# A change to a kernel

A Trainium2 kernel in Tile for eight cores. Each change is traced through the code before it is run; then its result is given, and at the end why.

## The inputs

From the reference program:

~~~python
D_MODEL = 1024
BATCH = 1
SEQ = 512
DEPTH = 1
D_MIX = D_MODEL
D_ATTN = D_MIX // 2
N_ATTN_HEADS = 8
HEAD_DIM = D_ATTN // N_ATTN_HEADS
D_CONV = D_MIX - D_ATTN
CONV_WIDTH = 31
Q_BLOCK = 128
D_IN_PROJ = 3 * D_ATTN + N_ATTN_HEADS + 2 * D_CONV
N_KEYS = 128
N_EXPERTS = N_KEYS * N_KEYS
PEER_HEADS = 8
PEER_QUERY_DIM = 256
PEER_HALF = PEER_QUERY_DIM // 2
PEER_TOPK = 16
PEER_CHUNK = 128
D_PLE = 256
EPS = 1e-6
LN_EPS = 1e-5
kernel_name = "hymba_fox_conformer_peer_layer"
_drawn_inputs = setup_float32
def setup_float32(seed: int = 0) -> dict:
    key = jax.random.key(0)
    ks = jax.random.split(key, 24)
    f32 = jnp.float32
    nrm = lambda k, shape, sc: jax.random.normal(k, shape, f32) * sc
    gain = lambda k, shape: 1.0 + 0.05 * jax.random.normal(k, shape, f32)
    L = DEPTH
    return {
        "x": nrm(ks[0], (BATCH, SEQ, D_MODEL), 1.0),
        "p": nrm(ks[1], (DEPTH, BATCH, SEQ, D_PLE), 1.0),
        "ln_mix": gain(ks[2], (L, D_MODEL)),
        "w_in": nrm(ks[3], (L, D_MODEL, D_IN_PROJ), D_MODEL ** -0.5),
        "b_fgate": 2.0 + 0.5 * jax.random.normal(ks[4], (L, N_ATTN_HEADS), f32),
        "q_norm": gain(ks[5], (L, HEAD_DIM)),
        "k_norm": gain(ks[6], (L, HEAD_DIM)),
        "conv_w": nrm(ks[7], (L, CONV_WIDTH, 1, D_CONV), CONV_WIDTH ** -0.5),
        "conv_b": nrm(ks[8], (L, D_CONV), 0.02),
        "conv_ln_g": gain(ks[9], (L, D_CONV)),
        "conv_ln_b": nrm(ks[10], (L, D_CONV), 0.02),
        "attn_out_norm": gain(ks[11], (L, D_ATTN)),
        "conv_out_norm": gain(ks[12], (L, D_CONV)),
        "w_out": nrm(ks[13], (L, D_MIX, D_MODEL), D_MIX ** -0.5),
        "ln_ffn": gain(ks[14], (L, D_MODEL)),
        "w_peer_q": nrm(ks[15], (L, D_MODEL, PEER_HEADS * PEER_QUERY_DIM), D_MODEL ** -0.5),
        "sub_keys1": nrm(ks[16], (L, N_KEYS, PEER_HALF), PEER_HALF ** -0.5),
        "sub_keys2": nrm(ks[17], (L, N_KEYS, PEER_HALF), PEER_HALF ** -0.5),
        "expert_u": nrm(ks[18], (L, N_EXPERTS, D_MODEL), D_MODEL ** -0.5),
        "expert_v": nrm(ks[19], (L, N_EXPERTS, D_MODEL), PEER_HEADS ** -0.5),
        "ln_pl": gain(ks[20], (L, D_MODEL)),
        "w_pl_gate": nrm(ks[21], (L, D_MODEL, D_MODEL), D_MODEL ** -0.5),
        "w_pl_proj": nrm(ks[22], (L, D_PLE, D_MODEL), D_PLE ** -0.5),
    }
def setup_float32(seed=0):
    import zlib
    import numpy as np
    out = dict(_drawn_inputs(seed))
    spreads = {}
    factors = {'conv_ln_b': 3.472, 'ln_pl': 8.0}
    for name, (base, spread) in spreads.items():
        noise = np.random.default_rng([zlib.crc32(name.encode()), seed]).standard_normal(out[name].shape)
        drawn = base * np.exp(spread * noise) if base else spread * noise
        out[name] = __import__('jax').numpy.asarray(drawn.astype(out[name].dtype))
    for name, factor in factors.items():
        out[name] = (out[name] * factor).astype(out[name].dtype)
    return out
def setup_inputs():
    return {k: jnp.asarray(v).astype(jnp.bfloat16) for k, v in setup_float32(0).items()}
~~~

## The kernel

This version passes the check below.

~~~python
import numpy as np
import ml_dtypes
import concourse.bass as bass
import concourse.tile as tile
from concourse import mybir
F32 = mybir.dt.float32
BF = mybir.dt.bfloat16
I32 = mybir.dt.int32
AF = mybir.ActivationFunctionType
OP = mybir.AluOpType
AX = mybir.AxisListType
PSUM = bass.MemoryType.PSUM
GROUPS = [list(range(8))]
ALL = ("core_a", "core_b", "hbm")
def input_shard_spec():
    return {
        "b_fgate": (None, ALL),
        "conv_w": (None, None, None, ALL),
        "conv_b": (None, ALL),
        "expert_u": (None, ALL, None),
        "expert_v": (None, ALL, None),
    }
def bc(ap, axis, n):
    u = ap.unsqueeze(axis)
    shape = list(u.shape)
    shape[axis] = n
    return u.to_broadcast(shape)
SEGS = [(0, 1, 16, 0), (1, 1, 8, 16), (2, 2, 5, 24), (4, 4, 3, 34), (8, 8, 1, 46)]
NC_ = 54
LIFE = {'hgb': (1, 1.5), 'xm': (0, 1), 'w': (0, 1), 'wsq': (0, 1), 'wgc': (0, 1), 'yac': (0, 1), 'yna': (0, 1), 'ync': (0, 1), 's2': (0, 1), 'yT2': (1, 1), 'kn': (0, 1), 'xT0': (0, 0), 'xT1': (0, 0), 'cwr': (0, 0), 'cst': (0, 1), 'g24': (0, 0), 'gcol': (0, 5), 'nr': (0, 0), 'sq64': (0, 0), 'gmix_b': (0, 0), 'gmix': (0, 0), 'qkg': (0, 0), 'bfg': (0, 0), 'cwb': (0, 0), 'cbias_b': (0, 0), 'cbias': (0, 0), 'xT': (0, 0), 'win': (0, 0), 'xsq': (0, 0), 'zf': (0, 0), 'ms': (0, 0), 'r': (0, 0), 'sqk': (0, 0), 'ssk': (0, 0), 'epq': (0, 0), 'qkn': (0, 0), 'qt0': (0, 0), 'qkgain': (0, 0), 'vn': (0, 0), 'fl': (0, 0), 'bff': (0, 0), 'fa': (0, 0), 'lf': (0, 0), 'Fn': (0, 0), 'ag': (0, 0), 'eg': (0, 0), 'ud': (0, 0), 'qaT': (0, 0), 'kaT': (0, 0), 'uT': (0, 0), 'cwf': (0, 0), 'dw': (0, 0), 'cvT': (0, 0), 'ysend': (0, 1), 'gains': (0, 1), 'yrecv': (1, 1), 'sq': (1, 1), 'st': (0, 1), 'mo': (0, 1), 'ra': (0, 1), 'mu2': (0, 1), 'yn': (1, 1), 't0': (0, 1), 'e0': (0, 1), 'ta': (1, 1), 'rcv': (0, 1), 'hsq': (1, 1), 'rb': (1, 1.5), 'hg': (1, 1.5), 'wo': (0, 1), 'xo': (0, 1), 'po': (0, 4), 'wp': (2, 4), 'yT': (1, 1), 'pT2': (0, 0), 'xn': (1, 1.5), 'wq': (0, 1.5), 'UT': (0, 3), 'xall': (1, 3), 'k12T': (0, 5), 'qT': (1.5, 5), 'iotam': (0, 5), 'iota_i': (0, 5), 'cit': (0, 5), 'ha': (2, 5), 'vv': (2, 5), 'wg': (2, 5), 'precv': (3.5, 5), 'oall': (5, 5), 'h2p': (3.5, 5), 'h2T': (3.5, 5), 'h2g': (3.5, 5), 'h2s': (3.5, 5), 'r2': (3.5, 5), 'th': (3.5, 5), 'osend': (3.5, 5), 'hT': (1, 5), 'hnat': (1, 5), 'pph': (1, 5), 'xg': (0, 0), 'gsend0': (2, 4), 'gsend1': (2, 4), 'gall0': (2, 4), 'gall1': (2, 5), 'pe0': (0, 0), 'pe1': (0, 0), 'pe2': (0, 0), 'pe3': (0, 0), 'pT0': (0, 0), 'pT1': (0, 0), 'pT2_': (0, 0), 'pT3': (0, 0), 'nm': (0, 0), 'sm': (0, 0), 'rc': (0, 0), 'sqc': (0, 1), 'sqa': (0, 1), 'rv': (0, 1), 's1': (0, 1), 'ysa': (0, 1), 'ysc': (0, 1), 'yrc': (0, 1), 'yra': (0, 1), 'arrived': (1, 5), 'ppT': (4, 4), 'oall0': (4.5, 5), 'oall1': (4.5, 5)}
def kernel(tc: tile.TileContext, ins: dict, outs: list) -> None:
    nc = tc.nc
    V, S, G, T, D = nc.vector, nc.scalar, nc.gpsimd, nc.tensor, nc.sync
    out = outs[0]
    ET = mybir.EngineType
    order = tc.manual_schedule(engines={ET.PE, ET.DVE, ET.Activation, ET.SP})
    order.__enter__()
    pid = G.partition_id()
    pid_s = S.partition_id()
    def after(inst, dep):
        tc.add_manual_dep(inst.ins, dep.ins.name,
                          mybir.DependencyInfo(mybir.DependencyClass.Sync, mybir.DependencyReason.DATA), reason="order")
        return inst
    def behind(inst, dep):
        tc.add_manual_dep(inst.ins, dep.ins.name,
                          mybir.DependencyInfo(mybir.DependencyClass.NoSync, mybir.DependencyReason.DATA), reason="order")
        return inst
    sb = tc.alloc_tile_pool(name="sb", bufs=1)
    wk = tc.alloc_tile_pool(name="wk", bufs=2)
    wk1 = tc.alloc_tile_pool(name="wk1", bufs=1)
    pa = tc.alloc_tile_pool(name="pa", bufs=4, space=PSUM)
    pb = tc.alloc_tile_pool(name="pb", bufs=4, space=PSUM)
    placed = []
    def t_(shape, dt, name, a=None, b=None):
        a, b = LIFE.get(name, (0, 5)) if a is None else (a, b)
        size = int(np.prod(shape[1:])) * (4 if dt in (F32, I32) else 2)
        size = -(-size // 64) * 64
        off = 0
        for lo, hi in sorted((lo, hi) for lo, hi, pa_, pb_ in placed if pa_ <= b and a <= pb_):
            if off + size <= lo:
                break
            off = max(off, hi)
        placed.append((off, off + size, a, b))
        return sb.tile(list(shape), dt, name=name, offset=off)
    def PA(shape=(128, 512), dt=F32):
        return pa.tile(list(shape), dt, name="pa_t", tag="pa")
    def PB(shape=(128, 512), dt=F32):
        return pb.tile(list(shape), dt, name="pb_t", tag="pb")
    p_ = np.arange(128)
    csa = np.concatenate([np.eye(128), np.concatenate([np.eye(64), np.eye(64)], 0)], 1).astype(ml_dtypes.bfloat16)
    cols = []
    cols.append(np.where(p_[None, :] > p_[:, None], -1e30, 0.0))
    selj = np.zeros((128, 4, 64))
    for j in range(4):
        for p in range(128):
            selj[p, j, j * 16 + p % 16] = 1
    cols.append(selj.reshape(128, 256))
    cols.append(np.broadcast_to(np.repeat(np.arange(16), 16)[None, :], (128, 256)))
    fold = np.zeros((128, 2, 4, 16))
    for p in range(128):
        fold[p, (p // 16) % 2, p // 32, p % 16] = 1
    cols.append(fold.reshape(128, 128))
    cbf = np.concatenate(cols, 1).astype(ml_dtypes.bfloat16)
    cf = np.concatenate([
        (p_[None, :] >= p_[:, None]) * 1.0,
        np.ones((128, 128)),
        (p_[None, :] % 16 == p_[:, None] % 16) * 1.0,
    ], 1).astype(np.float32)
    code = np.zeros(NC_, np.int32)
    for a0, na, nb, off in SEGS:
        for a in range(na):
            for b in range(nb):
                code[off + a * nb + b] = (a0 + a) * 16 + b
    ci = np.broadcast_to(np.tile(code, 2)[None], (128, 2 * NC_)).astype(np.int32)
    ca_d = nc.inline_tensor(csa, name="cst_a")
    cb_d = nc.inline_tensor(cbf, name="cst_bf")
    cf_d = nc.inline_tensor(cf, name="cst_f")
    ci_d = nc.inline_tensor(np.ascontiguousarray(ci), name="cst_i")
    x = ins["x"][0]
    xT0 = t_((128, 8, 256), BF, "xT0")
    xT1 = [t_((128, 8, 128), BF, "xT1%d" % i, 0, 0) for i in range(2)]
    D.dma_start_transpose(xT0[:], x[0:256, :])
    cst = t_((128, 192), BF, "cst")
    g24 = t_((24, 128), BF, "g24")
    cwr = t_((16, 128), BF, "cwr")
    V.memset(cwr[:], 0.0)
    S.dma_start(g24[0:8, :], ins["ln_mix"][0].rearrange("(c p) -> c p", p=128))
    S.dma_start(cst[:], ca_d[:, :])
    S.dma_start(g24[8:16, :], ins["ln_ffn"][0].rearrange("(c p) -> c p", p=128))
    S.dma_start(g24[16:24, :], ins["ln_pl"][0].rearrange("(c p) -> c p", p=128))
    cw_d = ins["conv_w"][0, :, 0, :]
    S.dma_start(cwr[0:15, :], cw_d[0:30, :].rearrange("(m a) c -> m (a c)", a=2))
    S.dma_start(cwr[15:16, 0:64], cw_d[30:31, :])
    S.preload_act_table_set("natural_log_exp_and_others")
    ident = cst[:, 0:128]
    i2s = cst[:, 128:192]
    win = t_((128, 8, 321), BF, "win")
    w_in = ins["w_in"][0].rearrange("(c p) n -> p c n", p=128)
    wl = []
    with nc.allow_non_contiguous_dma(reason="one gate column"):
        wl.append(G.dma_start(win[:, :, 320:321], w_in[:, :, bass.ds(pid + 1536, 1)]))
    for n, base in enumerate([0, 512, 1024, 1544, 2056]):
        eng, p = (S, pid_s) if n in (1, 3) else (G, pid)
        wl.append(eng.dma_start(win[:, :, n * 64:(n + 1) * 64], w_in[:, :, bass.ds(p * 64 + base, 64)]))
    after(D.dma_start_transpose(xT1[0][:], x[256:384, :]), wl[2])
    xt1 = D.dma_start_transpose(xT1[1][:], x[384:512, :])
    cb = t_(cbf.shape, BF, "cb")
    neg = cb[:, 0:128]
    selj_t = cb[:, 128:384].rearrange("p (j m) -> p j m", j=4)
    iota16 = cb[:, 384:640].rearrange("p (j k) -> p j k", j=16)
    foldm = cb[:, 640:768].rearrange("p (a m) -> p a m", a=2)
    bfg = t_((128, 1), BF, "bfg")
    G.dma_start(bfg[:], ins["b_fgate"][0].partition_broadcast(128))
    qkg = t_((128, 2, 64), BF, "qkg")
    G.dma_start(qkg[:, 0, :], ins["q_norm"][0].partition_broadcast(128))
    G.dma_start(qkg[:, 1, :], ins["k_norm"][0].partition_broadcast(128))
    cft = t_(cf.shape, F32, "cft")
    G.dma_start(cft[:], cf_d[:, :])
    tri, ones_f, selm = cft[:, 0:128], cft[:, 128:256], cft[:, 256:384]
    with nc.allow_non_contiguous_dma(reason="conv bias"):
        cbias_b = t_((64, 1), BF, "cbias_b")
        G.dma_start(cbias_b[:], ins["conv_b"].rearrange("a c -> c a"))
    xo = t_((64, 1024), BF, "xo")
    po = t_((64, 256), BF, "po")
    pin = ins["p"][0, 0]
    G.dma_start(xo[:], x.rearrange("(l s) n -> l s n", s=8)[:, bass.ds(pid, 1), :])
    G.dma_start(po[:], pin.rearrange("(l s) n -> l s n", s=8)[:, bass.ds(pid, 1), :])
    UT = t_((128, 8, 2048), BF, "UT")
    eu = ins["expert_u"][0]
    k12T = t_((128, 2, 128), BF, "k12T")
    iota_i = t_((128, 4, 128), I32, "iota_i")
    G.iota(iota_i[:], [[0, 4], [1, 128]], base=0, channel_multiplier=0)
    iotam = t_((128, 128, 16), BF, "iotam")
    G.iota(iotam[:], [[1, 128], [0, 16]], base=0, channel_multiplier=0, allow_small_or_imprecise_dtypes=True)
    wq = t_((128, 8, 2048), BF, "wq")
    wq_d = ins["w_peer_q"][0].rearrange("(c p) n -> p c n", p=128)
    def warm(n):
        wps = PB((128, 512))
        for _ in range(n):
            T.matmul(wps[:], wsc[:, 0:128], wsc[:], start=True, stop=True)
    wsc = t_((128, 512), BF, "wsc")
    V.memset(wsc[:], 0.0)
    ones_b = t_((128, 128), BF, "ones_b")
    V.memset(ones_b[:], 1.0)
    warm(5)
    eps6 = t_((128, 1), F32, "eps6")
    V.memset(eps6[:], 1e-6)
    eps6x4 = t_((128, 1), F32, "eps6x4")
    V.memset(eps6x4[:], 4e-6)
    mhalf = t_((128, 1), F32, "mhalf")
    V.memset(mhalf[:], -0.5)
    one = t_((128, 1), F32, "one")
    V.memset(one[:], 1.0)
    uT = t_((128, 544), BF, "uT")
    V.memset(uT[:], 0.0)
    qkn = t_((128, 4, 2, 72), BF, "qkn")
    V.memset(qkn[:, :, 0, 64:67], 1.0)
    lf = t_((128, 2, 4), F32, "lf")
    V.memset(lf[:, 1, :], 0.0)
    gps0 = PB((128, 24), BF)
    T.transpose(gps0[:], g24[:], ident[0:24, 0:24])
    gcol = t_((128, 24), F32, "gcol")
    V.tensor_copy(gcol[:], gps0[:])
    gmix, gffn, gpl = gcol[:, 0:8], gcol[:, 8:16], gcol[:, 16:24]
    warm(3)
    cwp = PB((128, 16), BF)
    T.transpose(cwp[:], cwr[:], ident[0:16, 0:16])
    warm(5)
    xg = t_((128, 8, 512), BF, "xg")
    xsq = t_((128, 8, 512), BF, "xsq")
    ssk = t_((128, 4, 2), F32, "ssk")
    sq64 = t_((128, 64), F32, "sq64")
    rs_ps = PB((128, 4))
    def x_in(xT, hs, k):
        for c in range(8):
            V.tensor_scalar(xg[:, c, hs], xT[:, c, :], gmix[:, c:c + 1], None, OP.mult)
        S.activation(xsq[:, 0:k, hs], xT[:, 0:k, :], AF.Square)
        V.tensor_tensor(xsq[:, k:8, hs], xT[:, k:8, :], xT[:, k:8, :], OP.mult)
    def sums(i):
        for c in range(8):
            T.matmul(rs_ps[:, i:i + 1], xsq[:, c, i * 128:(i + 1) * 128], ones_b[:, 0:1], start=(c == 0), stop=(c == 7))
    def z_mm(i):
        zp = PA((128, 321))
        for c in range(8):
            T.matmul(zp[:], xg[:, c, i * 128:(i + 1) * 128], win[:, c, :], start=(c == 0), stop=(c == 7))
        return zp
    ms = t_((128, 4), F32, "ms")
    r = t_((128, 4), F32, "r")
    nr = t_((128, 4), F32, "nr")
    epq = t_((128, 4), F32, "epq")
    fl = t_((128, 4), F32, "fl")
    fa = t_((128, 4), F32, "fa")
    eg = t_((128, 4, 64), F32, "eg")
    ud = t_((128, 4, 64), BF, "ud")
    vn = t_((128, 4, 64), BF, "vn")
    Fn = t_((128, 4), F32, "Fn")
    zps = {}
    def p_rms(h):
        hc = slice(2 * h, 2 * h + 2)
        V.tensor_scalar(ms[:, hc], rs_ps[:, hc], 1.0 / 1024, 1e-6, OP.mult, OP.add)
        V.tensor_scalar(epq[:, hc], ms[:, hc], 64e-6, None, OP.mult)
        S.activation(r[:, hc], ms[:, hc], AF.Ln)
        S.activation(r[:, hc], r[:, hc], AF.Exp, scale=-0.5)
        V.tensor_scalar(nr[:, hc], r[:, hc], -1.0, None, OP.mult)
    def p_sq(i):
        S.activation(sq64[:], zps[i][:, 0:64], AF.Square, accum_out=ssk[:, i, 0:1])
        S.activation(sq64[:], zps[i][:, 64:128], AF.Square, accum_out=ssk[:, i, 1:2])
    def p_eg(i):
        V.tensor_scalar(eg[:, i, :], zps[i][:, 256:320], nr[:, i:i + 1], 40.0, OP.mult, OP.min)
    def p_f(i):
        V.tensor_scalar(fl[:, i:i + 1], zps[i][:, 320:321], r[:, i:i + 1], bff[:, 0:1], OP.mult, OP.add)
    def p_sig(h):
        e = eg[:, 2 * h:2 * h + 2, :]
        S.activation(e, e, AF.Exp)
        S.activation(e, e, AF.Ln, bias=one[:])
        S.activation(e, e, AF.Exp, scale=-1.0)
    def p_fa():
        V.scalar_tensor_tensor(fa[:], fl[:], -1.0, fl[:], OP.mult, OP.min)
        S.activation(fa[:], fa[:], AF.Exp)
        S.activation(fa[:], fa[:], AF.Ln, bias=one[:])
        V.tensor_scalar(fl[:], fl[:], 0.0, None, OP.min)
    def p_ssk():
        V.tensor_tensor(ssk[:], ssk[:], bc(epq[:], 2, 2), OP.add)
        S.activation(ssk[:], ssk[:], AF.Ln, scale=1.0 / 64)
        S.activation(ssk[:], ssk[:], AF.Exp, scale=-0.5)
    def p_lf():
        V.tensor_tensor(lf[:, 0, :], fl[:], fa[:], OP.subtract)
        for i in range(1, 4):
            V.tensor_tensor(lf[:, 1, i:i + 1], lf[:, 1, i - 1:i], lf[:, 0, i - 1:i], OP.add)
    def p_cum():
        F_ps = PB((128, 4))
        T.matmul(F_ps[:], tri, lf[:, 0, :], start=True, stop=False)
        T.matmul(F_ps[:], ones_f, lf[:, 1, :], start=False, stop=True)
        return F_ps
    def p_u(i):
        V.scalar_tensor_tensor(ud[:, i, :], zps[i][:, 192:256], r[:, i:i + 1], eg[:, i, :], OP.mult, OP.mult)
    def p_q(i):
        V.scalar_tensor_tensor(qkn[:, i, 0, 0:64], zps[i][:, 0:64], ssk[:, i, 0:1], qkgain[:], OP.mult, OP.mult)
    def p_k(i):
        S.activation(qkn[:, i, 1, 0:64], zps[i][:, 64:128], AF.Copy, scale=ssk[:, i, 1:2])
    def p_v(i):
        S.activation(vn[:, i, :], zps[i][:, 128:192], AF.Copy, scale=r[:, i:i + 1])
    def p_F(F_ps):
        V.tensor_scalar(Fn[:], F_ps[:], -1.0, None, OP.mult)
        V.tensor_copy(qkn[:, :, 1, 64], Fn[:])
        V.tensor_copy(ysc[:], sps["y"][:])
        V.tensor_tensor(Fn[:], Fn[:], qkn[:, :, 1, 64], OP.subtract)
        p_q(0)
        V.tensor_copy(qkn[:, :, 1, 65], Fn[:])
        p_q(1)
        V.tensor_tensor(Fn[:], Fn[:], qkn[:, :, 1, 65], OP.subtract)
        p_q(3)
        V.tensor_copy(qkn[:, :, 1, 66], Fn[:])
        p_q(2)
    qaTs = [t_((67, 256), BF, "qaT%d" % h, 0, 0) for h in range(2)]
    kaT = t_((67, 512), BF, "kaT")
    def tr_qk(which, i0, i1):
        tp = PB((128, 512), BF)
        for i in range(i0, i1):
            T.transpose(tp[0:67, i * 128:(i + 1) * 128], qkn[:, i, which, 0:67], ident)
        return tp
    def tr_u(h):
        tps = [PB((128, 256)) for _ in range(2)]
        for i in range(2):
            for a in range(2):
                T.matmul(tps[a][64 * a:64 * a + 64, i * 128:(i + 1) * 128], ud[:, 2 * h + i, :], ident,
                         start=(i == 0), stop=(i == 1))
        V.tensor_copy(uT[0:64, 30 + 256 * h:286 + 256 * h], tps[0][0:64, :])
        S.activation(uT[64:128, 29 + 256 * h:285 + 256 * h], tps[1][64:128, :], AF.Copy)
    ysa = t_((128, 4, 64), BF, "ysa")
    ysc = t_((128, 4, 64), BF, "ysc")
    pes = [t_((128, 512), BF, "pe%d" % i) for i in range(4)]
    pTs = [t_((128, 512), BF, "pT%d" % i) for i in range(4)]
    nm = t_((128, 4), F32, "nm")
    sm = t_((128, 4), F32, "sm")
    rc = t_((128, 4), F32, "rc")
    cvT = t_((128, 512), BF, "cvT")
    dw = t_((128, 16, 64), BF, "dw")
    sps = {}
    def conv(h):
        sps["c", h] = PB((128, 256))
        for m in range(0, 16, 2):
            for a in range(2):
                T.matmul(sps["c", h][64 * a:64 * a + 64, :], dw[:, m + a, :],
                         uT[:, 2 * (m + a) + 256 * h:2 * (m + a) + 256 * h + 256], start=(m == 0), stop=(m == 14))
    def conv_out(h):
        S.activation(cvT[:, 256 * h:256 * h + 256], sps["c", h][:], AF.Identity, bias=cbias[:])
    def conv_tr():
        tc_ = PB((128, 4, 64))
        for i in range(4):
            T.matmul(tc_[:, i, :], cvT[:, i * 128:(i + 1) * 128], i2s, start=True, stop=True)
        sps["y"] = tc_
    def a_mm(i):
        W = (i + 1) * 128
        sps[i] = PA((128, 512))
        T.matmul(sps[i][:, 0:W], qaTs[i // 2][:, i % 2 * 128:(i % 2 + 1) * 128], kaT[:, 0:W], start=True, stop=False)
        T.matmul(sps[i][:, W - 128:W], ident, neg, start=False, stop=True)
    def a_max(i):
        W = (i + 1) * 128
        V.tensor_reduce(nm[:, i:i + 1], sps[i][:, 0:W], AX.X, OP.max, negate=True)
    def a_exp(i):
        W = (i + 1) * 128
        return S.activation(pes[i][:, 0:W], sps[i][:, 0:W], AF.Exp, bias=nm[:, i:i + 1], accum_out=sm[:, i:i + 1])
    def a_t(i):
        tp = PB((128, 512), BF)
        for kb in range(i + 1):
            T.transpose(tp[:, kb * 128:(kb + 1) * 128], pes[i][:, kb * 128:(kb + 1) * 128], ident)
        if i < 2:
            S.activation(pTs[i][:, 0:(i + 1) * 128], tp[:, 0:(i + 1) * 128], AF.Copy)
        else:
            V.tensor_copy(pTs[i][:, 0:(i + 1) * 128], tp[:, 0:(i + 1) * 128])
    def a_v(i):
        if "o" not in sps:
            sps["o"] = PB((128, 4, 64))
        for kb in range(i + 1):
            T.matmul(sps["o"][:, i, :], pTs[i][:, kb * 128:(kb + 1) * 128], vn[:, kb, :], start=(kb == 0), stop=(kb == i))
    x_in(xT0, slice(0, 256), 5)
    bff = t_((128, 1), F32, "bff")
    qkgain = t_((128, 64), F32, "qkgain")
    cbias = t_((128, 1), F32, "cbias")
    V.memset(cbias[:], 0.0)
    V.tensor_tensor(dw[:], bc(i2s, 1, 16), bc(cwp[:], 2, 64), OP.mult)
    sums(0)
    sums(1)
    zps[0] = z_mm(0)
    zps[1] = z_mm(1)
    warm(2)
    D.dma_start(cb[:], cb_d[:, :])
    kn = t_((128, 2, 128), BF, "kn")
    D.dma_start(kn[:, 0, :], ins["sub_keys1"][0])
    D.dma_start(kn[:, 1, :], ins["sub_keys2"][0])
    gains = t_((128, 4, 64), BF, "gains")
    for n, nm_ in enumerate(["attn_out_norm", "conv_out_norm", "conv_ln_g", "conv_ln_b"]):
        D.dma_start(gains[:, n, :], bc(ins[nm_][0].rearrange("(r c) -> r c", r=8), 1, 16))
    cit = t_((128, 2 * NC_), I32, "cit")
    D.dma_start(cit[:], ci_d[:, :])
    after(D.dma_start_transpose(UT[:, :, 0:256], eu[0:256, :]), xt1)
    wo = t_((128, 8, 1024), BF, "wo")
    w_out = ins["w_out"][0].rearrange("(k p) n -> p k n", p=128)
    for k in range(8):
        for b in range(2):
            D.dma_start(wo[:, k, b * 512:(b + 1) * 512], w_out[:, k, b * 512:(b + 1) * 512])
    wq_loads = []
    for b in range(4):
        for i in range(8):
            wq_loads.append(D.dma_start(wq[:, i, b * 512:(b + 1) * 512], wq_d[:, i, b * 512:(b + 1) * 512]))
    V.tensor_scalar(ms[:, 0:2], rs_ps[:, 0:2], 1.0 / 1024, 1e-6, OP.mult, OP.add)
    V.tensor_scalar(epq[:, 0:2], ms[:, 0:2], 64e-6, None, OP.mult)
    S.activation(r[:, 0:2], ms[:, 0:2], AF.Ln)
    S.activation(r[:, 0:2], r[:, 0:2], AF.Exp, scale=-0.5)
    x_in(xT1[0], slice(256, 384), 6)
    x_in(xT1[1], slice(384, 512), 6)
    p_sq(0)
    p_sq(1)
    V.tensor_scalar(nr[:, 0:2], r[:, 0:2], -1.0, None, OP.mult)
    p_eg(0)
    p_eg(1)
    p_v(0)
    p_v(1)
    zps[2] = z_mm(2)
    sums(2)
    sums(3)
    zps[3] = z_mm(3)
    warm(3)
    V.tensor_scalar(ms[:, 2:4], rs_ps[:, 2:4], 1.0 / 1024, 1e-6, OP.mult, OP.add)
    S.activation(r[:, 2:4], ms[:, 2:4], AF.Ln)
    S.activation(r[:, 2:4], r[:, 2:4], AF.Exp, scale=-0.5)
    p_sig(0)
    V.tensor_copy(bff[:], bfg[:])
    V.tensor_scalar(epq[:, 2:4], ms[:, 2:4], 64e-6, None, OP.mult)
    V.tensor_scalar(nr[:, 2:4], r[:, 2:4], -1.0, None, OP.mult)
    p_eg(2)
    p_eg(3)
    p_sig(1)
    p_u(0)
    p_u(1)
    p_f(0)
    p_f(1)
    tr_u(0)
    p_u(2)
    p_u(3)
    p_f(2)
    p_f(3)
    tr_u(1)
    p_sq(2)
    conv(0)
    p_fa()
    p_sq(3)
    V.tensor_copy(cbias[0:64, :], cbias_b[:])
    conv_out(0)
    conv(1)
    p_lf()
    conv_out(1)
    F_ps = p_cum()
    conv_tr()
    warm(5)
    p_ssk()
    V.tensor_tensor(qkgain[:], qkg[:, 0, :], qkg[:, 1, :], OP.mult)
    V.tensor_scalar(qkgain[:], qkgain[:], 0.125, None, OP.mult)
    for i in (2, 3):
        V.tensor_scalar(vn[:, i, :], zps[i][:, 128:192], r[:, i:i + 1], None, OP.mult)
    for i in range(4):
        p_k(i)
    p_F(F_ps)
    def exch(dst, src, stream, **kw):
        with tc.collective(replica_groups=GROUPS, shared_outs=[dst], sems=1, stream=stream) as cc:
            (recv,) = cc.sems
            inc = cc.remote_dma_broadcast_einops(dst, src, remote_sem=recv, **kw)
            cc.wait_inc(recv, inc, acquire=[dst])
    yrc = t_((128, 4, 64), BF, "yrc")
    yra = t_((128, 4, 64), BF, "yra")
    exch(yrc[:].rearrange("p i c -> p (i c)"), ysc[:].rearrange("p i c -> p (i c)"), "e1c", rearrange="R (j S) c -> S (R j) c")
    tk = tr_qk(1, 0, 4)
    tq1 = tr_qk(0, 2, 4)
    tq0 = tr_qk(0, 0, 2)
    V.tensor_copy(kaT[:], tk[0:67, :])
    S.activation(qaTs[1][:], tq1[0:67, 256:512], AF.Copy)
    S.activation(qaTs[0][:], tq0[0:67, 0:256], AF.Copy)
    sqc = t_((128, 4, 64), F32, "sqc")
    sqa = t_((128, 4, 64), F32, "sqa")
    st = t_((128, 2, 4), F32, "st")
    mo = t_((128, 2, 4), F32, "mo")
    rv = t_((128, 4), F32, "rv")
    mu2 = t_((128, 4), F32, "mu2")
    xm = t_((128, 4, 64), F32, "xm")
    t0 = t_((128, 4, 64), F32, "t0")
    e0 = t_((128, 4, 64), F32, "e0")
    w = t_((128, 4, 64), F32, "w")
    wsq = t_((128, 4, 64), F32, "wsq")
    wgc = t_((128, 4, 64), F32, "wgc")
    yac = t_((128, 4, 64), F32, "yac")
    yna = t_((128, 4, 64), BF, "yna")
    ync = t_((128, 4, 64), BF, "ync")
    s1 = t_((128, 4), F32, "s1")
    s2 = t_((128, 4), F32, "s2")
    ra = t_((128, 4), F32, "ra")
    rcv = t_((128, 4), F32, "rcv")
    for i in (3, 2, 1, 0):
        a_mm(i)
    V.tensor_reduce(st[:, 1, :], yrc[:], AX.X, OP.add)
    S.activation(sqc[:], yrc[:], AF.Square)
    a_max(3)
    a_exp(3)
    V.tensor_reduce(st[:, 0, :], sqc[:], AX.X, OP.add)
    stp = PB((128, 2, 4))
    T.matmul(stp[:].rearrange("p a i -> p (a i)"), selm, st[:].rearrange("p a i -> p (a i)"), start=True, stop=True)
    warm(2)
    a_max(2)
    a_exp(2)
    a_max(1)
    gate_wq = a_exp(1)
    a_max(0)
    a_exp(0)
    V.tensor_scalar(mo[:], stp[:], 1.0 / 512, None, OP.mult)
    for h in range(2):
        hh = slice(2 * h, 2 * h + 2)
        G.tensor_tensor(xm[:, hh, :], yrc[:, hh, :], bc(mo[:, 1, hh], 2, 64), OP.subtract)
        G.tensor_tensor(xm[:, hh, :], xm[:, hh, :], bc(gains[:, 2, :], 1, 2), OP.mult)
    V.tensor_tensor(mu2[:], mo[:, 1, :], mo[:, 1, :], OP.mult)
    V.tensor_tensor(mu2[:], mo[:, 0, :], mu2[:], OP.subtract)
    V.tensor_scalar(rv[:], mu2[:], 0.0, 1e-5, OP.max, OP.add)
    S.activation(rv[:], rv[:], AF.Ln)
    S.activation(rv[:], rv[:], AF.Exp, scale=-0.5)
    a_t(3)
    a_t(2)
    a_v(3)
    a_t(1)
    a_v(2)
    a_t(0)
    a_v(1)
    a_v(0)
    for i in range(4):
        gate_wq = V.scalar_tensor_tensor(t0[:, i, :], xm[:, i, :], rv[:, i:i + 1], gains[:, 3, :], OP.mult, OP.add)
    for i in range(15, 32):
        after(wq_loads[i], gate_wq)
    V.tensor_scalar(e0[:], t0[:], -1.0, 40.0, OP.mult, OP.min)
    V.reciprocal(rc[:], sm[:])
    V.tensor_tensor(ysa[:], sps["o"][:], bc(rc[:], 2, 64), OP.mult)
    exch(yra[:].rearrange("p i c -> p (i c)"), ysa[:].rearrange("p i c -> p (i c)"), "e1a", rearrange="R (j S) c -> S (R j) c")
    halves = [slice(0, 2), slice(2, 4)]
    for hh in halves:
        S.activation(e0[:, hh, :], e0[:, hh, :], AF.Exp)
    V.tensor_scalar(e0[:], e0[:], 1.0, None, OP.add)
    V.reciprocal(e0[:], e0[:])
    V.tensor_tensor(w[:], t0[:], e0[:], OP.mult)
    def rms_sums(src, sq, acc, nv):
        for i in range(4):
            if i < nv:
                V.scalar_tensor_tensor(sq[:, i, :], src[:, i, :], 1.0, src[:, i, :], OP.mult, OP.mult, accum_out=acc[:, i:i + 1])
            else:
                S.activation(sq[:, i, :], src[:, i, :], AF.Square, accum_out=acc[:, i:i + 1])
        sp = PB((128, 4))
        T.matmul(sp[:], selm, acc[:], start=True, stop=True)
        return sp
    def rms_scale(dst, sp):
        S.activation(dst[:], sp[:], AF.Ln, bias=eps6[:], scale=1.0 / 512)
        S.activation(dst[:], dst[:], AF.Exp, scale=-0.5)
    hps = [PA((128, 4, 64)) for _ in range(2)]
    for n in range(8):
        T.matmul(hps[n // 4][:, n % 4, :], xo[:, n * 128:(n + 1) * 128], ident[0:64, 0:64], start=(n % 4 == 0), stop=False)
    hn_ps = PA((128, 2, 256))
    for g in range(2):
        for q in range(4):
            T.matmul(hn_ps[32 * q:32 * q + 32, g, :], ident[0:64, 32 * g:32 * g + 32], xo[:, q * 256:(q + 1) * 256],
                     start=(g == 0), stop=False)
    tkk = PB((128, 2, 128), BF)
    for f in range(2):
        T.transpose(tkk[:, f, :], kn[:, f, :], ident)
    warm(4)
    sp2 = rms_sums(w, wsq, s2, 3)
    warm(3)
    G.tensor_tensor(wgc[:], w[:], bc(gains[:, 1, :], 1, 4), OP.mult)
    rms_scale(rcv, sp2)
    sp1 = rms_sums(yra, sqa, s1, 4)
    V.tensor_tensor(ync[:], wgc[:], bc(rcv[:], 2, 64), OP.mult)
    G.tensor_tensor(yac[:], yra[:], bc(gains[:, 0, :], 1, 4), OP.mult)
    yT2 = t_((128, 8, 4, 16), BF, "yT2")
    def folded(part, src):
        fp = PB((128, 4, 64))
        for i in range(4):
            for par in range(2):
                T.matmul(fp[64 * par:64 * par + 64, i, :], src[:, i, :], foldm[:, par, :], start=(i == 0), stop=(i == 3))
        return lambda: V.tensor_copy(yT2[:, 4 * part:4 * part + 4, :, :].rearrange("p r i j -> p i r j"),
                                     fp[:].rearrange("p i (r j) -> p i r j", r=4))
    def h_t(part, n0, n1):
        for n in range(n0, n1):
            for k in range(4 * part, 4 * part + 4):
                T.matmul(hps[n // 4][:, n % 4, :], wo[:, k, n * 128:(n + 1) * 128], yT2[:, k, :, :].rearrange("p i j -> p (i j)"),
                         start=False, stop=(part == 0 and k == 3 and n % 4 == 3))
    def h_nat(k0, k1):
        for k in range(k0, k1):
            for g in range(2):
                for q in range(4):
                    T.matmul(hn_ps[32 * q:32 * q + 32, g, :], yT2[:, k, 2 * g:2 * g + 2, :].rearrange("p i j -> p (i j)"),
                             wo[:, k, q * 256:(q + 1) * 256], start=False, stop=(k == 3 and g == 1))
    rms_scale(ra, sp1)
    folded(1, ync)()
    warm(2)
    h_t(1, 0, 4)
    V.tensor_tensor(yna[:], yac[:], bc(ra[:], 2, 64), OP.mult)
    copy_a = folded(0, yna)
    h_t(1, 4, 8)
    copy_a()
    h_t(0, 0, 8)
    h_nat(4, 6)
    hT = t_((128, 8, 64), F32, "hT")
    hsq = t_((128, 8, 64), BF, "hsq")
    hg = t_((128, 8, 64), F32, "hg")
    hgb = t_((128, 8, 64), BF, "hgb")
    for a in range(2):
        n4 = slice(4 * a, 4 * a + 4)
        S.activation(hsq[:, n4, :], hps[a][:], AF.Square)
        V.tensor_tensor(hg[:, n4, :], hps[a][:], bc(gffn[:, n4], 2, 64), OP.mult)
    for a in range(2):
        n4 = slice(4 * a, 4 * a + 4)
        V.tensor_copy(hgb[:, n4, :], hg[:, n4, :])
    ssp = PB((128, 64))
    for n in range(8):
        T.matmul(ssp[:], ones_b[:], hsq[:, n, :], start=(n == 0), stop=(n == 7))
    rb = t_((128, 64), F32, "rb")
    S.activation(rb[:], ssp[:], AF.Ln, bias=eps6[:], scale=1.0 / 1024)
    S.activation(rb[:], rb[:], AF.Exp, scale=-0.5)
    S.preload_act_table_set("gelu_apprx_tanh_and_others")
    xn = t_((128, 8, 64), BF, "xn")
    xall = t_((128, 8, 8, 64), BF, "xall")
    for a in range(2):
        n4 = slice(4 * a, 4 * a + 4)
        V.tensor_tensor(xn[:, n4, :], hg[:, n4, :], bc(rb[:], 1, 4), OP.mult)
        exch(xall[:, :, n4, :].rearrange("p r c t -> p r (c t)"), xn[:, n4, :].rearrange("p c t -> p (c t)"), "e2%d" % a,
             repeat="R p f -> S p R f")
    V.tensor_copy(k12T[:], tkk[:])
    hnat = t_((128, 2, 256), F32, "hnat")
    arrived = t_((1, 256), BF, "arrived")
    D.dma_start(arrived[:], xall[0:1, 0, 2:6, :])
    for e0_, e1_ in ((256, 512), (512, 1024), (1024, 1536), (1536, 2048)):
        ut_last = D.dma_start_transpose(UT[:, :, e0_:e1_], eu[e0_:e1_, :])
    h_nat(6, 8)
    qT = t_((128, 2, 2, 8, 32), BF, "qT")
    for hh in range(2):
        qp = PB((128, 8, 64))
        for m in range(8):
            col = (hh * 8 + m) * 128
            for c in range(8):
                T.matmul(qp[:, m, :], wq[:, c, col:col + 128], hgb[:, c, :], start=(c == 0), stop=(c == 7))
        for f in range(2):
            V.tensor_tensor(qT[:, f, :, hh * 4:(hh + 1) * 4, :].rearrange("p a h t -> p h a t"),
                            qp[:].rearrange("p (h f) (a t) -> p f h a t", f=2, a=2)[:, f],
                            bc(rb[:].rearrange("p (a t) -> p a t", a=2), 1, 4), OP.mult)
        if hh == 0:
            for a in range(2):
                V.tensor_copy(hT[:, 4 * a:4 * a + 4, :], hps[a][:])
    vv = t_((128, 16, 1024), BF, "vv")
    ev = ins["expert_v"][0].rearrange("(e p) n -> p e n", p=128)
    vv_loads = [D.dma_start(vv[:, i * 2:(i + 1) * 2, :], ev[:, i * 2:(i + 1) * 2, :]) for i in range(8)]
    wp = t_((128, 2, 1024), BF, "wp")
    D.dma_start(wp[:], ins["w_pl_proj"][0].rearrange("(c p) n -> p c n", p=128))
    wg = t_((128, 8, 1024), BF, "wg")
    D.dma_start(wg[:], ins["w_pl_gate"][0].rearrange("(c p) n -> p c n", p=128))
    ha = t_((128, 16, 4, 8, 16), BF, "ha")
    def u_block(e):
        up = PA((128, 8, 64))
        for c in range(8):
            T.matmul(up[:], UT[:, c, e * 128:(e + 1) * 128], xall[:, :, c, :], start=(c == 0), stop=(c == 7))
        S.activation(ha[:, e, :, :, :], up[:].rearrange("p r (i j) -> p i r j", i=4), AF.Gelu_apprx_tanh)
    h_nat(0, 4)
    s_all = []
    for a in range(2):
        s_ps = PB((128, 2, 2, 128))
        for f in range(2):
            for rr in range(2):
                T.matmul(s_ps[:, f, rr, :], qT[:, f, a, 4 * rr:4 * rr + 4, :].rearrange("p h t -> p (h t)"),
                         k12T[:, f, :], start=True, stop=True)
        s_all.append(s_ps)
    V.tensor_copy(hnat[:], hn_ps[:])
    def topk_a(a):
        spk = wk1.tile([128, 4, 128], I32, name="spk")
        V.scalar_tensor_tensor(spk[:].rearrange("p f k -> p (f k)"),
                               s_all[a][:].bitcast(I32).rearrange("p f r k -> p (f r k)"), ~127,
                               iota_i[:].rearrange("p r k -> p (r k)"), OP.bitwise_and, OP.bitwise_or)
        spf = spk[:].bitcast(F32)
        v12 = wk.tile([128, 4, 16], F32, name="v12")
        sr = wk1.tile([128, 4, 128], F32, name="sr")
        for b in range(4):
            V.max(v12[:, b, 0:8], spf[:, b, :])
        for b in range(4):
            V.match_replace(sr[:, b, :], v12[:, b, 0:8], spf[:, b, :], -3e38)
        for b in range(4):
            V.max(v12[:, b, 8:16], sr[:, b, :])
        ii = wk.tile([128, 4, 16], I32, name="ii")
        ib = wk.tile([128, 4, 16], BF, name="ib")
        cand = wk.tile([128, 2, NC_], F32, name="cand")
        for n, (a0, na, nb, off) in enumerate(SEGS):
            V.tensor_tensor(cand[:, :, off:off + na * nb].rearrange("p r (a b) -> p r a b", a=na),
                            bc(v12[:, 0:2, a0:a0 + na], 3, nb), bc(v12[:, 2:4, 0:nb], 2, na), OP.add)
            if n == 0:
                V.tensor_scalar(ii[:], v12[:].bitcast(I32), 127, None, OP.bitwise_and)
        V.tensor_copy(ib[:], ii[:])
        candp = wk.tile([128, 2, NC_], I32, name="candp")
        V.scalar_tensor_tensor(candp[:].rearrange("p r k -> p (r k)"),
                               cand[:].bitcast(I32).rearrange("p r k -> p (r k)"), ~255,
                               cit[:], OP.bitwise_and, OP.bitwise_or)
        cpf = candp[:].bitcast(F32)
        kk = wk.tile([128, 2, 16], F32, name="kk")
        cr = wk.tile([128, 2, NC_], F32, name="cr")
        for rr in range(2):
            V.max(kk[:, rr, 0:8], cpf[:, rr, :])
        for rr in range(2):
            V.match_replace(cr[:, rr, :], kk[:, rr, 0:8], cpf[:, rr, :], -3e38)
        for rr in range(2):
            V.max(kk[:, rr, 8:16], cr[:, rr, :])
        eg2 = wk.tile([128, 2, 16], F32, name="eg2")
        abi = wk.tile([128, 2, 32], I32, name="abi")
        kki = kk[:].bitcast(I32).rearrange("p r k -> p (r k)")
        V.tensor_scalar(abi[:, 0, :], kki, 4, 15, OP.logical_shift_right, OP.bitwise_and)
        V.tensor_scalar(abi[:, 1, :], kki, 15, None, OP.bitwise_and)
        V.tensor_tensor(eg2[:], kk[:], bc(kk[:, :, 0], 2, 16), OP.subtract)
        abb = wk.tile([128, 4, 16], BF, name="abb")
        V.tensor_copy(abb[:], abi[:].rearrange("p f (r k) -> p (f r) k", r=2))
        return ib, abb, eg2
    def topk_b(ib, abb, eg2):
        S.activation(eg2[:], eg2[:], AF.Tanh, scale=0.5)
        val = wk.tile([128, 3, 32], BF, name="val")
        oh = wk1.tile([128, 4, 16, 16], BF, name="oh")
        V.tensor_tensor(oh[:], bc(abb[:], 2, 16), bc(iota16, 1, 4), OP.is_equal)
        den = wk.tile([128, 2, 16], F32, name="den")
        V.tensor_scalar(den[:], eg2[:], -1.0, 1.0, OP.mult, OP.add)
        oh2 = wk1.tile([128, 4, 16, 16], BF, name="oh2")
        V.tensor_tensor(oh2[:], oh[:], bc(ib[:], 3, 16), OP.mult)
        V.reciprocal(den[:], den[:])
        with nc.allow_low_precision("exact small integers"):
            V.tensor_reduce(val[:, 0:2, :].rearrange("p f (r k) -> p (f r) k", r=2), oh2[:].rearrange("p b j k -> p b k j"), AX.X, OP.add)
        V.scalar_tensor_tensor(eg2[:], eg2[:], 1.0, den[:], OP.add, OP.mult)
        zs = wk.tile([128, 2], F32, name="zs")
        V.tensor_reduce(zs[:], eg2[:], AX.X, OP.add)
        V.reciprocal(zs[:], zs[:])
        V.tensor_tensor(val[:, 2, :].rearrange("p (r k) -> p r k", r=2), eg2[:], bc(zs[:], 2, 16), OP.mult)
        vT = wk.tile([128, 3, 32], BF, name="vT")
        V.transpose(vT[:].rearrange("p n k -> p (n k)"), val[:].rearrange("p n k -> p (n k)"))
        return vT
    galls = []
    def g_hot(vT, ch):
        ts = slice(ch * 16, ch * 16 + 16)
        p1 = wk.tile([128, 128, 16], BF, name="p1")
        p2 = wk.tile([128, 128, 16], BF, name="p2")
        V.tensor_tensor(p2[:], iotam[:], bc(vT[:, 1, ts], 1, 128), OP.is_equal)
        V.tensor_tensor(p1[:], iotam[:], bc(vT[:, 0, ts], 1, 128), OP.is_equal)
        V.tensor_tensor(p1[:], p1[:], bc(vT[:, 2, ts], 1, 128), OP.mult)
        return p1, p2
    def g_chunk(hot, ch, gsend):
        p1, p2 = hot
        for q4 in range(4):
            gp = (PA if q4 == 3 else PB)((128, 4, 128))
            for tt in range(4):
                k = q4 * 4 + tt
                T.matmul(gp[:, tt, :], p2[:, :, k], p1[:, :, k], start=True, stop=True)
            t0_ = ch * 16 + q4 * 4
            last = S.activation(gsend[:, :, :, t0_:t0_ + 4].rearrange("p c i t -> p t (c i)"), gp[:], AF.Copy)
        return last
    def g_send(a, gsend):
        gall = t_((128, 8, 16, 32), BF, "gall%d" % a)
        exch(gall[:].rearrange("p r i t -> p r (i t)"), gsend[:].rearrange("p s i t -> p s (i t)"), "e3%d" % a,
             rearrange="R p S f -> S p R f")
        galls.append(gall)
    def mul_half(j, e0_):
        g = galls[j // 2][:].rearrange("p r e (i j) -> p i e r j", i=2)[:, j % 2]
        V.tensor_tensor(ha[:, e0_:e0_ + 8, j, :, :], ha[:, e0_:e0_ + 8, j, :, :], g[:, e0_:e0_ + 8], OP.mult)
    precv = t_((128, 4, 1024), BF, "precv")
    def v_part(j, c0, c1):
        n = c1 - c0
        psend = t_((128, n), BF, "psendh%d" % c0, 4.5, 5)
        ps = PA((128, n))
        def part(e0, e1):
            for e in range(e0, e1):
                T.matmul(ps[:], ha[:, e, j, :, :].rearrange("p r j -> p (r j)"), vv[:, e, c0:c1],
                         start=(e == 0), stop=(e == 15))
            if e1 == 16:
                if n <= 384:
                    S.activation(psend[:], ps[:], AF.Copy)
                else:
                    S.activation(psend[:, 0:n // 2], ps[:, 0:n // 2], AF.Copy)
                    V.tensor_copy(psend[:, n // 2:n], ps[:, n // 2:n])
                exch(precv[:, j, c0:c1], psend[:], "r%d%d" % (j, c0), rearrange="R (S j) f -> S (R j) f")
        return part
    def v_tile(j):
        psend = wk.tile([128, 1024], BF, name="psend")
        ps0, ps1 = PA((128, 512)), PA((128, 512))
        for e in range(16):
            lw = ha[:, e, j, :, :].rearrange("p r j -> p (r j)")
            T.matmul(ps0[:], lw, vv[:, e, 0:512], start=(e == 0), stop=(e == 15))
            T.matmul(ps1[:], lw, vv[:, e, 512:1024], start=(e == 0), stop=(e == 15))
        S.activation(psend[:, 0:512], ps0[:], AF.Copy)
        V.tensor_copy(psend[:, 512:1024], ps1[:])
        exch(precv[:, j, :], psend[:], "r%d" % j, rearrange="R (S j) f -> S (R j) f")
    gsends = [t_((128, 8, 16, 32), BF, "gsend0")] * 2
    tk0 = topk_a(0)
    u_block(0)
    u_block(1)
    vT0 = topk_b(*tk0)
    for e in range(2, 8):
        u_block(e)
    hot = g_hot(vT0, 0)
    g_chunk(hot, 0, gsends[0])
    u_block(8)
    hot = g_hot(vT0, 1)
    sent = g_chunk(hot, 1, gsends[0])
    after(vv_loads[4], sent)
    after(sent, ut_last)
    g_send(0, gsends[0])
    tk1 = topk_a(1)
    vT1 = topk_b(*tk1)
    u_block(9)
    u_block(10)
    for e in range(11, 15):
        u_block(e)
    hot = g_hot(vT1, 0)
    g_chunk(hot, 0, gsends[1])
    u_block(15)
    mul_half(0, 0)
    hot = g_hot(vT1, 1)
    g_chunk(hot, 1, gsends[1])
    g_send(1, gsends[1])
    mul_half(0, 8)
    mul_half(1, 0)
    mul_half(1, 8)
    v_tile(0)
    ppT = t_((128, 2, 64), BF, "ppT")
    tp = PB((128, 2, 64), BF)
    for c in range(2):
        T.transpose(tp[:, c, :], po[:, c * 128:(c + 1) * 128], ident[0:64, 0:64])
    V.tensor_copy(ppT[:], tp[:])
    for j in (2, 3):
        mul_half(j, 0)
        mul_half(j, 8)
    v_tile(1)
    pph = t_((128, 2, 256), F32, "pph")
    ppp = PB((128, 2, 256))
    for c in range(2):
        for g in range(2):
            for q in range(4):
                T.matmul(ppp[32 * q:32 * q + 32, g, :], ppT[:, c, 32 * g:32 * g + 32], wp[:, c, q * 256:(q + 1) * 256],
                         start=(c == 0 and g == 0), stop=(c == 1 and g == 1))
    V.tensor_scalar(pph[:], ppp[:], 0.5, None, OP.mult)
    V.tensor_tensor(hnat[:], hnat[:], pph[:], OP.add)
    ov = out[0].rearrange("(g l r) (q n) -> g q l r n", g=2, r=8, q=4)
    tails = {}
    def tail_tiles(g):
        d = {"g": g}
        d["pTp"] = PB((128, 8, 32))
        d["pnat"] = PB((128, 256))
        d["h2T"] = t_((128, 8, 32), F32, "h2T%d" % g, 4.5, 5)
        d["h2g"] = t_((128, 8, 32), BF, "h2g%d" % g, 4.5, 5)
        d["h2s"] = t_((128, 8, 32), BF, "h2s%d" % g, 4.5, 5)
        d["h2p"] = t_((128, 256), F32, "h2p%d" % g, 4.5, 5)
        return d
    def tail_sum(d, n0, n1, between=lambda: None):
        g, sl = d["g"], slice(32 * d["g"], 32 * d["g"] + 32)
        for n in range(n0, n1):
            for i in range(2):
                j = 2 * g + i
                T.matmul(d["pTp"][:, n, i * 16:(i + 1) * 16], precv[:, j, n * 128:(n + 1) * 128],
                         selj_t[:, j, j * 16:(j + 1) * 16], start=True, stop=True)
        between()
        V.tensor_tensor(d["h2T"][:, n0:n1, :], hT[:, n0:n1, sl], d["pTp"][:, n0:n1, :], OP.add)
        S.activation(d["h2s"][:, n0:n1, :], d["h2T"][:, n0:n1, :], AF.Square)
        V.tensor_tensor(d["h2g"][:, n0:n1, :], d["h2T"][:, n0:n1, :], bc(gpl[:, n0:n1], 2, 32), OP.mult)
        for i in range(2):
            j = 2 * g + i
            for q in range(n0 // 2, n1 // 2):
                T.matmul(d["pnat"][32 * q:32 * q + 32, :], selj_t[:, j, sl], precv[:, j, q * 256:(q + 1) * 256],
                         start=(i == 0), stop=(i == 1))
    def tail_nat(d, n0, n1):
        g, pr = d["g"], slice(16 * n0, 16 * n1)
        V.tensor_tensor(d["h2p"][pr, :], hnat[pr, g, :], d["pnat"][pr, :], OP.add)
    def tail_gate(d, n0, n1):
        if n0 == 0:
            d["gps"] = PA((128, 256))
            d["ss2"] = PA((128, 1))
        for n in range(n0, n1):
            for q in range(4):
                T.matmul(d["ss2"][32 * q:32 * q + 32, :], d["h2s"][:, n, :], ones_b[:, 0:1], start=(n == 0), stop=(n == 7))
        for n in range(n0, n1):
            for q in range(4):
                T.matmul(d["gps"][32 * q:32 * q + 32, :], d["h2g"][:, n, :], wg[:, n, q * 256:(q + 1) * 256],
                         start=(n == 0), stop=(n == 7))
    def tail_r2(d):
        d["r2"] = wk.tile([128, 1], F32, name="r2")
        V.tensor_scalar(d["r2"][:], d["ss2"][:], 4.0 / 1024, 4e-6, OP.mult, OP.add)
        G.tensor_tensor(d["r2"][:], d["r2"][:], mhalf[:], OP.pow)
    def tail_tanh(d):
        d["th"] = t_((128, 256), F32, "th%d" % d["g"], 4.5, 5)
        S.activation(d["th"][:], d["gps"][:], AF.Tanh, scale=d["r2"][:])
    def tail_mul(d):
        V.tensor_tensor(d["th"][:], d["th"][:], pph[:, d["g"], :], OP.mult)
    def tail_out(d, engs):
        g, th = d["g"], d["th"]
        osend = t_((128, 256), BF, "osend%d" % g, 4.5, 5)
        V.tensor_tensor(osend[:], th[:], d["h2p"][:], OP.add)
        oall = t_((128, 8, 256), BF, "oall%d" % g)
        n = 2
        for a in range(n):
            pr = slice(a * 64, 128 if n == 1 else a * 64 + 64)
            exch(oall[pr], osend[pr], "e4%d%d" % (g, a), repeat="R p f -> S p R f")
        for a in range(n):
            engs[a].dma_start(ov[g, 4 * a // n:4 * (a + 1) // n], oall[128 * a // n:128 * (a + 1) // n, :, :])
    v_tile(2)
    d0, d1 = tail_tiles(0), tail_tiles(1)
    v_part(3, 0, 512)(0, 16)
    tail_sum(d0, 0, 8)
    tail_nat(d0, 0, 8)
    v_part(3, 512, 896)(0, 16)
    v_part(3, 896, 1024)(0, 16)
    tail_sum(d1, 0, 4)
    tail_nat(d1, 0, 4)
    tail_gate(d0, 0, 8)
    tail_r2(d0)
    tail_tanh(d0)
    tail_gate(d1, 0, 4)
    tail_sum(d1, 4, 8, lambda: tail_mul(d0))
    tail_out(d0, (D, D))
    tail_gate(d1, 4, 8)
    tail_r2(d1)
    tail_nat(d1, 4, 8)
    tail_tanh(d1)
    tail_mul(d1)
    tail_out(d1, (D, S))
    order.__exit__(None, None, None)
    for p in (pb, pa, wk1, wk, sb):
        p.release()
~~~

## The check

Each version is built for the chip and then run in the instruction-level simulator with its race detector on. The run must end, and the outputs must be finite and agree with the reference within bounds. A version can fail by a data race, a semaphore race, a deadlock, NaN or inf, wrong values, a read of memory that it has not written, or a refusal by the build. The simulator fills memory that was never written with NaN and refuses most reads of bytes that still belong to an earlier tile. Tile gives a tile its slot at its first write; tiles of one tag take their slots in the order in which the code first writes them, while other ready work may be reordered; a deadlock over slots is found when the kernel is built. The race detector takes semaphore waits and drains, with what follows from them, as order. Queue order serves between TensorE's matmuls and transposes, except in the row-tile case below; on another engine it does not order a compute instruction's write after an earlier compute instruction's read, whatever the distance. It also counts as data races, when nothing orders them, two engines on one PSUM bank and 32-partition quadrant, reads included; two matmuls from different row tiles of one tiling mode into one bank and quadrant; and two Pool instructions in which different Q7 cores both read or both write the same 16 partitions, the cores being counted from each operand's start partition. A wait on an engine's compute instruction covers its earlier compute instructions. Most reads of SBUF or PSUM bytes last written under another tensor's name are refused, padding included.

## Change 1, to the kernel above

~~~diff
--- before.py
+++ after.py
@@ -190,12 +190,14 @@
     xsq = t_((128, 8, 512), BF, "xsq")
     ssk = t_((128, 4, 2), F32, "ssk")
     sq64 = t_((128, 64), F32, "sq64")
+    sqv = t_((128, 64), F32, "sqv", 0, 0)
     rs_ps = PB((128, 4))
     def x_in(xT, hs, k):
         for c in range(8):
             V.tensor_scalar(xg[:, c, hs], xT[:, c, :], gmix[:, c:c + 1], None, OP.mult)
         S.activation(xsq[:, 0:k, hs], xT[:, 0:k, :], AF.Square)
-        V.tensor_tensor(xsq[:, k:8, hs], xT[:, k:8, :], xT[:, k:8, :], OP.mult)
+        if k < 8:
+            V.tensor_tensor(xsq[:, k:8, hs], xT[:, k:8, :], xT[:, k:8, :], OP.mult)
     def sums(i):
         for c in range(8):
             T.matmul(rs_ps[:, i:i + 1], xsq[:, c, i * 128:(i + 1) * 128], ones_b[:, 0:1], start=(c == 0), stop=(c == 7))
@@ -344,7 +346,6 @@
     sums(1)
     zps[0] = z_mm(0)
     zps[1] = z_mm(1)
-    warm(2)
     D.dma_start(cb[:], cb_d[:, :])
     kn = t_((128, 2, 128), BF, "kn")
     D.dma_start(kn[:, 0, :], ins["sub_keys1"][0])
@@ -368,15 +369,15 @@
     V.tensor_scalar(epq[:, 0:2], ms[:, 0:2], 64e-6, None, OP.mult)
     S.activation(r[:, 0:2], ms[:, 0:2], AF.Ln)
     S.activation(r[:, 0:2], r[:, 0:2], AF.Exp, scale=-0.5)
-    x_in(xT1[0], slice(256, 384), 6)
-    x_in(xT1[1], slice(384, 512), 6)
+    x_in(xT1[0], slice(256, 384), 8)
+    x_in(xT1[1], slice(384, 512), 8)
     p_sq(0)
     p_sq(1)
     V.tensor_scalar(nr[:, 0:2], r[:, 0:2], -1.0, None, OP.mult)
+    p_v(0)
+    p_v(1)
     p_eg(0)
     p_eg(1)
-    p_v(0)
-    p_v(1)
     zps[2] = z_mm(2)
     sums(2)
     sums(3)
@@ -402,9 +403,11 @@
     p_f(2)
     p_f(3)
     tr_u(1)
-    p_sq(2)
     conv(0)
     p_fa()
+    for a in range(2):
+        V.scalar_tensor_tensor(sqv[:], zps[2][:, 64 * a:64 * a + 64], 1.0, zps[2][:, 64 * a:64 * a + 64], OP.mult, OP.mult,
+                               accum_out=ssk[:, 2, a:a + 1])
     p_sq(3)
     V.tensor_copy(cbias[0:64, :], cbias_b[:])
     conv_out(0)
@@ -500,9 +503,11 @@
     halves = [slice(0, 2), slice(2, 4)]
     for hh in halves:
         S.activation(e0[:, hh, :], e0[:, hh, :], AF.Exp)
-    V.tensor_scalar(e0[:], e0[:], 1.0, None, OP.add)
-    V.reciprocal(e0[:], e0[:])
-    V.tensor_tensor(w[:], t0[:], e0[:], OP.mult)
+    for hh in halves:
+        S.activation(e0[:, hh, :], e0[:, hh, :], AF.Ln, bias=one[:])
+    for hh in halves:
+        S.activation(e0[:, hh, :], e0[:, hh, :], AF.Exp, scale=-1.0)
+        V.tensor_tensor(w[:, hh, :], t0[:, hh, :], e0[:, hh, :], OP.mult)
     def rms_sums(src, sq, acc, nv):
         for i in range(4):
             if i < nv:
~~~

### Trace

1. The hunks in order.
 - A new SBUF tile `sqv`, `(128, 64)` F32, life (0, 0), 256 bytes per partition, is placed right after `sq64`.
 - `x_in` puts its VectorE square behind `if k < 8`.
 - `warm(2)`, one PB tile with two matmuls, is removed after `zps[1] = z_mm(1)`.
 - `x_in` for `xT1[0]` and `xT1[1]` now gets k = 8, where 6 stood.
 - `p_v(0)`, `p_v(1)` move ahead of `p_eg(0)`, `p_eg(1)`.
 - `p_sq(2)` on ScalarE is replaced by two `V.scalar_tensor_tensor` calls after `p_fa()`. They read `zps[2]`, write `sqv`, and accumulate into `ssk[:, 2, a:a+1]`.
 - The sigmoid of `t0` changes from VectorE add and reciprocal to ScalarE Ln and Exp, with the multiply into `w` done in two halves.

2. Placement. `t_` is first-fit over lifetimes, so a new tile moves later ones. Summing in bytes: `xT0` and the two `xT1` tiles end at 8192, `cst` is at [8192, 8576), `win` ends at 14272, `UT` at 53056, `wq` at 92480, `gcol` at 96448, `xg` and `xsq` at 112832, `sq64` at 113152. `sqv` is [113152, 113408), and later phase-0 tiles rise by 256. `cit`, which lives to 5, goes from 131584 to 131840.

3. Does the shift put a later tile over bytes still needed? The doubtful life is `cst` (0, 1), because `ident` is still read for the `po` transposes after `v_tile(0)`. Tiles starting after 1: `qT` (2048 bytes) fits first at [11648, 13696), behind `hnat` at 9600. `vv` takes [59712, 92480), exactly the bytes of `wq`. `wp` takes [3072, 7168) and `ppT` takes [0, 256). None of these lies over 8192..8576, and all of these offsets are below `sq64`, so `sqv` leaves them alone. Tiles of life 4.5 come after the transposes. `cst` is safe.

4. The upper holes. `xall` is [96448, 104640) and `wg` [104640, 121024). `gsend0` fits before `cit`. `ha` follows `cit` at 132288, and `gall0` and `gall1` end at 165056. The wk and wk1 tiles are roughly 36 KB more (`p1`, `p2`, `psend` doubled, and `oh`, `oh2`, `spk`, `sr`). That is about 201,000 bytes against the Trainium skill's usable space of about 208 KiB. The space holds.

5. `x_in` with k = 8. `xsq[:, 0:8, hs]` is written whole by `S.activation(xsq[:, 0:k, hs], xT[:, 0:k, :], AF.Square)`. The guard skips the empty slice `k:8`. The first call keeps k = 5, so chunks 5, 6 and 7 still come from VectorE. `sums(2)` and `sums(3)` read columns 256..511, all eight chunks written. No byte is left unwritten.

6. The removed `warm(2)`. Its tile `wps` has no reader and carries no data. PB first writes here run `cwp`, `warm(5)`, `rs_ps`, then `warm(2)`, `warm(3)`, two tiles of `tr_u(0)`, two of `tr_u(1)`. Could a shorter distance make a slot wait on itself? The fourth allocation after `rs_ps` was the second `tr_u(0)` tile and is now the first `tr_u(1)` tile. The last read of `rs_ps` is `V.tensor_scalar(ms[:, 2:4], rs_ps[:, 2:4], ...)`, issued ahead of both. `cwp` is read by `dw`, which stands ahead of `sums(0)`. No cycle.

7. The `p_v`/`p_eg` swap. `p_v` reads `zps[i][:, 128:192]` and `r` on ScalarE. `p_eg` reads `zps[i][:, 256:320]` and `nr` on VectorE. `nr[:, 0:2]` is written before both. The two engines share a bank, and Tile serialises same-bank pairs of different engines. Only the issue order changes.

8. The new square, trip a = 0: in0 is `zps[2][:, 0:64]`, in1 is `zps[2][:, 0:64]`, out is `sqv[:]`, accumulator `ssk[:, 2, 0:1]`. Trip a = 1: both inputs are `zps[2][:, 64:128]`, accumulator `ssk[:, 2, 1:2]`. Columns 0..63 are q and 64..127 are k, as `p_sq` had them, so the indices are right. `z_mm(2)` wrote the bank before. Program order puts the readers `p_ssk`, `p_q(2)` and `p_k(2)` later, and Tile makes the waits. `sqv` is written twice on VectorE and never read.

9. Are the operands legal? `zps[2]` comes from `zp = PA((128, 321))`, and `pa` is declared `space=PSUM`. Both tensor inputs of the VectorE instruction are therefore in PSUM. The Trainium skill's PSUM page allows a VectorE instruction at most one tensor input from PSUM. Given two, trn2 reads the second as zeros and reports no error. Neither exempt form applies: in1 is a 64-column tensor, not a pointer scalar, and this is no MATCH_VALUE_LOAD pair. The similar call in `rms_sums` has SBUF sources (`w`, `yra`). The old `p_sq` used a one-input ACTIVATE.

10. Consequence by that rule. (z * 1.0) * 0 = 0, so `ssk[:, 2, 0]` and `ssk[:, 2, 1]` become 0. `p_ssk` adds `epq` = 64e-6 * ms, with ms near 1. `S.activation(ssk[:], ssk[:], AF.Ln, scale=1.0 / 64)` then takes ln(1e-6), and Exp with scale -0.5 gives about 1000 where about 1 belongs. `qkn` of block 2 is about a thousand times too large in both q and k. Scores of query block 2 against key block 2 grow about a millionfold, and those of query block 3 against key block 2 about a thousandfold. The softmax of blocks 2 and 3 collapses towards single keys.

11. Is it finite? The Ln argument stays positive, and scores near 1e6 fit bf16 and F32. `a_max` gives the negated maximum as bias, so the Exp arguments are at most about 0, and `sm` is at least about 1. No NaN arises, and later norms rescale ordinary values. The result is finite and wrong for tokens 256..511. A refusal of two PSUM inputs at build is conceivable, but the Trainium skill states none for this rule.

12. The sigmoid. `e0` = exp(min(-t0, 40)), then Ln with bias `one`, then Exp with scale -1 gives 1/(1 + exp(-t0)). At the cap, ln(1 + e^40) is 40. Each half of `w` multiplies after its own Exp, and halves 0:2 and 2:4 cover all four blocks. `one` is memset early with life (0, 5). Ln and Exp share the preloaded `natural_log_exp_and_others`. This agrees with the old form.

13. Weighing. Placement, slots, ordering and the sigmoid rewrite all hold. The fault lies in the pair of `scalar_tensor_tensor` calls with both tensor inputs from `zps[2]`. It is certain on every schedule if the second input reads as zeros, and it corrupts the q and k scales of block 2 without NaN. The forecast is wrong values. A build refusal is the nearest alternative. A pass remains possible only if the second PSUM read is served normally.

Verdict before the run: it gives wrong values (chance of passing: 27 in 100).

### Result

The version was refused by the build.

~~~text
AssertionError: scalar_tensor_tensor: in0 and in1 cannot both be in PSUM; an instruction reads at most one non-scalar input from PSUM (copy one to SBUF first)
~~~

## Trying a fix

Step 9 found the fault: in0 and in1 of the `scalar_tensor_tensor` into `sqv` are both slices of `zps[2]`, a PSUM tile. The build refuses what step 11 expected to run. The square needs an SBUF copy of the slice as its source, as the message advises.

~~~diff
--- before.py
+++ after.py
@@ -407,5 +407,6 @@
     p_fa()
     for a in range(2):
-        V.scalar_tensor_tensor(sqv[:], zps[2][:, 64 * a:64 * a + 64], 1.0, zps[2][:, 64 * a:64 * a + 64], OP.mult, OP.mult,
+        V.tensor_copy(sqv[:], zps[2][:, 64 * a:64 * a + 64])
+        V.scalar_tensor_tensor(sqv[:], sqv[:], 1.0, sqv[:], OP.mult, OP.mult,
                                accum_out=ssk[:, 2, a:a + 1])
     p_sq(3)
~~~

The copy has one PSUM input and the square none, so the refusal goes. `sqv` is F32, so the copy keeps every value, and the sums over q and k stay those of `p_sq`. Both trips reuse `sqv`, and Tile orders the second copy after the first square. No space is added. The in-place square and a fault hidden in the other hunks are the remaining risks; both look small beside the clean trace of placement, slots and sigmoid. Chance of passing: 88 in 100.

The patched version passed the check.

The run confirms that the refusal is gone and that the whole change passes with the square fed from `sqv`; the patched version was not run on a chip. The patch cures the fault and keeps the square on VectorE. It moves both inputs of the square to SBUF; the rule asks for only one of them, so the try's word that the square "needs" an SBUF copy as its source is stricter than the rule. It gives up the single instruction per trip: the second copy waits for the first square, since both use `sqv`. No run tested the other hunks alone. The printed code shows no other place to mend.

## Why change 1 failed

The rule is the one that step 9 took from the Trainium skill's PSUM page: a VectorE instruction may take at most one tensor input from PSUM, pointer scalars aside. The build enforces it as the instruction is constructed, so nothing was simulated. Before the change, `p_sq(2)` was protected because each of its ACTIVATEs has one tensor input.

On a chip. The build refuses this version, so no program exists and nothing reaches a chip.

The trace in hindsight. Step 9 found the fault and its rule. The false step is step 13's ranking of wrong values above a refusal by the build. It leans on step 11, which held a refusal to be merely "conceivable". The "no error" that step 9 quotes describes trn2 executing such an instruction; it does not show that the build lets it through. Steps 10 and 11 then worked out values of a program that was never built. Both operands name one PSUM tile in the printed code, and the check lists a refusal by the build, so an operand limit visible at construction pointed there. The 27 for passing was too high beside a certain breach.

Step 4's addresses hold: `cit` starts at 131840 and holds 432 bytes, padded to 448, so `ha` starts at 132288 and, with 16384 bytes, ends at 148672; `gall0` and `gall1` at 8192 each reach 165056, as stated.

To carry over. When a square or product moves from ScalarE to VectorE, check the memory of every tensor input: a VectorE instruction such as `scalar_tensor_tensor` whose in0 and in1 both lie in PSUM, in one tile or in two, is to be forecast as a build refusal. A pointer scalar does not count as a tensor input, and one tensor input from PSUM is allowed.
